# A change to a kernel

A Trainium2 kernel in Tile. Each change is traced through the code before it is run; then its result is given, and at the end why.

## The inputs

From the reference program:

~~~python
D_MODEL = 1024
BATCH = 1
SEQ = 1024
DEPTH = 1
MIX_WIDTH = D_MODEL
POOL_WIDTH = MIX_WIDTH // 2
POOL_WINDOWS = (2, 4, 8, 16)
N_POOL_GROUPS = len(POOL_WINDOWS)
POOL_GROUP_DIM = POOL_WIDTH // N_POOL_GROUPS
RET_WIDTH = MIX_WIDTH - POOL_WIDTH
RET_HEADS = 4
RET_HEAD_DIM = RET_WIDTH // RET_HEADS
RET_CHUNK = 128
ROPE_BASE = 10000.0
IN_WIDTH = POOL_WIDTH + 4 * RET_WIDTH
D_FF = 2816
EPS = 1e-6
kernel_name = "macaron_pool_retention_hybrid"
_drawn_inputs = setup_inputs
def setup_inputs(seed: int = 0) -> dict:
    key = jax.random.key(seed)
    ks = jax.random.split(key, 20)
    f32 = jnp.float32
    def nrm(k, shape, fan_in):
        return jax.random.normal(k, shape, f32) * (fan_in ** -0.5)
    def gain(k, shape):
        return 1.0 + 0.05 * jax.random.normal(k, shape, f32)
    L = DEPTH
    return {
        "x": jax.random.normal(ks[0], (BATCH, SEQ, D_MODEL), f32),
        "ffn1_norm": gain(ks[1], (L, D_MODEL)),
        "ffn1_w1": nrm(ks[2], (L, D_MODEL, D_FF), D_MODEL),
        "ffn1_w3": nrm(ks[3], (L, D_MODEL, D_FF), D_MODEL),
        "ffn1_w2": nrm(ks[4], (L, D_FF, D_MODEL), D_FF),
        "mix_norm": gain(ks[5], (L, D_MODEL)),
        "w_in": nrm(ks[6], (L, D_MODEL, IN_WIDTH), D_MODEL),
        "pool_w": nrm(ks[7], (L, N_POOL_GROUPS, POOL_GROUP_DIM, POOL_GROUP_DIM), POOL_GROUP_DIM),
        "pool_scale": gain(ks[8], (L, POOL_WIDTH)),
        "ret_norm": gain(ks[9], (L, RET_WIDTH)),
        "w_out": nrm(ks[10], (L, MIX_WIDTH, D_MODEL), MIX_WIDTH),
        "ffn2_norm": gain(ks[11], (L, D_MODEL)),
        "ffn2_w1": nrm(ks[12], (L, D_MODEL, D_FF), D_MODEL),
        "ffn2_w3": nrm(ks[13], (L, D_MODEL, D_FF), D_MODEL),
        "ffn2_w2": nrm(ks[14], (L, D_FF, D_MODEL), D_FF),
        "final_norm": gain(ks[15], (D_MODEL,)),
    }
def setup_inputs(seed=0):
    import zlib
    import numpy as np
    out = dict(_drawn_inputs(seed))
    spreads = {}
    factors = {'ret_norm': 3.411, 'ffn2_norm': 3.474}
    for name, (base, spread) in spreads.items():
        noise = np.random.default_rng([zlib.crc32(name.encode()), seed]).standard_normal(out[name].shape)
        drawn = base * np.exp(spread * noise) if base else spread * noise
        out[name] = __import__('jax').numpy.asarray(drawn.astype(out[name].dtype))
    for name, factor in factors.items():
        out[name] = (out[name] * factor).astype(out[name].dtype)
    return out
~~~

## The kernel

This version passes the check below.

~~~python
from contextlib import ExitStack
from itertools import chain
import concourse.bass as bass
import concourse.tile as tile
from concourse import mybir
from concourse._compat import with_exitstack
F32 = mybir.dt.float32
F32R = mybir.dt.float32r
AF = mybir.ActivationFunctionType
ALU = mybir.AluOpType
PSUM = bass.MemoryType.PSUM
DRAM = bass.MemoryType.DRAM
P = 128
T = 1024
D = 1024
FF = 2816
NK = D // P
NF = FF // P
HT = 512
EPS = 1e-6
HEADS = 4
WINDOWS = (2, 4, 8, 16)
CHUNKS = [list(range(a, b)) for a, b in ((0, 4), (4, 10), (10, 16), (16, 22))]
U = 512
PAD = 16
@with_exitstack
def block(ctx, tc, a):
    nc = tc.nc
    const = ctx.enter_context(tc.tile_pool(name="const", bufs=1))
    wp = ctx.enter_context(tc.tile_pool(name="wp", bufs=3))
    up = ctx.enter_context(tc.tile_pool(name="up", bufs=1))
    rp = ctx.enter_context(tc.tile_pool(name="rp", bufs=1))
    pp = ctx.enter_context(tc.tile_pool(name="pp", bufs=8, space=PSUM))
    dp = ctx.enter_context(tc.tile_pool(name="dp", bufs=1, space=DRAM))
    ones = const.tile([P, P], F32R, name="ones")
    raw = wp.tile([P, U], F32, name="raw", tag="raw")
    nc.vector.memset(raw[:, :P], 1.0)
    nc.scalar.copy(ones, raw[:, :P])
    cols = const.tile([P, 40], F32, name="cols")
    g_ffn1, g_mix, g_ffn2, g_fin = (cols[:, 8 * i:8 * i + 8] for i in range(4))
    g_ret, s_pool = cols[:, 32:36], cols[:, 36:40]
    invc = const.tile([P, 16], F32, name="invc")
    def ps(n=HT):
        t = pp.tile([P, HT], F32, name="ps", tag="ps")
        return t[:, :n]
    def split(src, hi, lo, lo_eng=None):
        nc.scalar.copy(hi, src)
        (lo_eng or nc.vector).tensor_tensor(out=lo, in0=src, in1=hi.bitcast(F32), op=ALU.subtract)
    early = {}
    def fetch(*key, into=None):
        if key not in early:
            raw = wp.tile([P, U], F32, name="raw", tag="raw")
            nc.sync.dma_start(out=raw, in_=a[key[0]][key[1:]])
            early[key] = into or tuple(wp.tile([P, U], F32R, name="w" + p, tag="w" + p) for p in "hl")
            split(raw, *early[key])
    def unit(*key, then=None):
        fetch(*key)
        if then:
            fetch(*then)
        return early.pop(key)
    def mm3(out, l, r, start, stop):
        (lh, ll), (rh, rl) = l, r
        nc.tensor.matmul(out, lh, rh, start=start, stop=False)
        nc.tensor.matmul(out, ll, rh, start=False, stop=False)
        nc.tensor.matmul(out, lh, rl, start=False, stop=stop)
    def cut(pair, *idx):
        return tuple(x[idx] for x in pair)
    def halves(n=2):
        return [slice(i * T // n, (i + 1) * T // n) for i in range(n)]
    HV = halves()
    class Norm:
        def __init__(self, tmp):
            self.tmp = tmp
            self.r = rp.tile([P, T], F32, name="r", tag="r")
        def add(self, x, sl, first):
            if first:
                nc.scalar.activation(self.r[:, sl], x, AF.Square)
                return
            sq = self.tmp.tile([P, HT], F32, name="sq", tag="t0", bufs=2)[:, :sl.stop - sl.start]
            nc.scalar.activation(sq, x, AF.Square)
            nc.vector.tensor_tensor(out=self.r[:, sl], in0=self.r[:, sl], in1=sq, op=ALU.add)
        def finish(self, sl, tmp=None):
            r = self.r[:, sl]
            s = (tmp or self.tmp).tile([P, HT], F32, name="rs", tag="t1", bufs=2)[:, :sl.stop - sl.start]
            for _ in rstd(r, D, r, s):
                pass
    def rstd(sq, n, r, s, eng=nc.vector):
        w = r.shape[-1]
        def t(tag, dt=F32):
            return rp.tile([P, HT], dt, name=tag, tag=tag)[:, :w]
        hi, lo = t("n0", F32R), t("n1", F32R)
        split(sq, hi, lo)
        yield
        o = ps(w)
        nc.tensor.matmul(o, ones, hi, start=True, stop=False)
        nc.tensor.matmul(o, ones, lo, start=False, stop=True)
        v = t("n2")
        nc.vector.tensor_scalar(out=v, in0=o, scalar1=1.0 / n, scalar2=EPS, op0=ALU.mult, op1=ALU.add)
        nc.scalar.activation(r, v, AF.Abs_reciprocal_sqrt)
        eng.tensor_tensor(out=s, in0=r, in1=r, op=ALU.mult)
        eng.tensor_tensor(out=s, in0=s, in1=v, op=ALU.mult)
        eng.tensor_scalar(out=s, in0=s, scalar1=-0.5, scalar2=1.5, op0=ALU.mult, op1=ALU.add)
        eng.tensor_tensor(out=r, in0=r, in1=s, op=ALU.mult)
    def u_tile(k, pool=up):
        return tuple(pool.tile([P, T], F32R, name=f"u{p}{k}", tag=f"u{p}{k}") for p in "hl")
    def scale_split(x, gain, hi, lo):
        nc.scalar.activation(hi, x, AF.Copy, scale=gain)
        nc.vector.scalar_tensor_tensor(
            out=lo, in0=x, scalar=gain, in1=hi.bitcast(F32), op0=ALU.mult, op1=ALU.subtract
        )
    def ffn(pool, x, u, r, w13, w2, norm, done, feed=None, after=None, last=False):
        keys, at, per = [], 0, U // P
        for fbs in CHUNKS:
            keys += [(w13, fb, w, kk) for fb in fbs for kk in range(2) for w in range(2)]
            keys += [(w2, at + i) for i in range(NK * len(fbs) // per)]
            at += NK * len(fbs) // per
        follow = dict(zip(keys, keys[1:] + [after]))
        def weights(*key):
            return unit(*key, then=follow[key])
        if feed:
            fetch(*keys[0])
            feed(0)
            follow[keys[0]] = None
        at = 0
        for ci, fbs in enumerate(CHUNKS):
            final = last and ci == len(CHUNKS) - 1
            g = {}
            for i, fb in enumerate(fbs):
                if last and i < 4:
                    g[fb] = u_tile(i)
                else:
                    g[fb] = tuple(pool.tile([P, T], F32R, name=f"g{p}{i}", tag=f"g{p}{i}") for p in "hl")
                acc = [[ps() for _ in HV] for _ in range(2)]
                for kk in range(2):
                    for w in range(2):
                        wu = weights(w13, fb, w, kk)
                        for k in range(4):
                            kb = 4 * kk + k
                            if feed and ci == i == w == 0 and kb < NK - 1:
                                feed(kb + 1)
                            st = cut(wu, slice(None), slice(k * P, k * P + P))
                            for h, sl in enumerate(HV):
                                mm3(acc[w][h], st, cut(u[kb], slice(None), sl), kb == 0, kb == NK - 1)
                    if norm:
                        norm.pop(0)()
                for h, sl in enumerate(HV):
                    s = pool.tile([P, HT], F32, name="s", tag="t0", bufs=2)
                    b = pool.tile([P, HT], F32, name="b", tag="t1", bufs=2)
                    nc.vector.tensor_tensor(out=s, in0=acc[0][h], in1=r[:, sl], op=ALU.mult)
                    nc.scalar.activation(s, s, AF.Silu)
                    nc.vector.tensor_tensor(out=b, in0=acc[1][h], in1=r[:, sl], op=ALU.mult)
                    nc.gpsimd.tensor_tensor(out=b, in0=s, in1=b, op=ALU.mult)
                    split(b, *cut(g[fb], slice(None), sl))
            tiles = [(d, fb) for d in range(NK) for fb in fbs]
            kept = {}
            def down(i):
                if i in kept:
                    return kept[i]
                if not final:
                    return weights(w2, at + i)
                if i < 3:
                    return unit(w2, at + i, then=(w2, at + i + 1) if i < 2 else None)
                if i % 2:
                    kept["u"] = u_tile(*[(4,), (5,), (6,), (7,), (0, ux)][(i - 3) // 2])
                fetch(w2, at + i, into=cut(kept["u"], slice(None), slice((i - 3) % 2 * U, (i - 3) % 2 * U + U)))
                kept[i] = unit(w2, at + i)
                return kept[i]
            runs = [[HV[0]], [slice(512, 768)], [slice(768, 1024)]] if final else [HV]
            for ri, sls in enumerate(runs):
                for i, (d, fb) in enumerate(tiles):
                    if i % per == 0:
                        wu = down(i // per)
                    if fb == fbs[0]:
                        acc = [ps(sl.stop - sl.start) for sl in sls]
                    st = cut(wu, slice(None), slice(i % per * P, i % per * P + P))
                    for o, sl in zip(acc, sls):
                        mm3(o, st, cut(g[fb], slice(None), sl), fb == fbs[0], fb == fbs[-1])
                    if fb != fbs[-1]:
                        continue
                    for o, sl in zip(acc, sls):
                        nc.vector.scalar_tensor_tensor(
                            out=x[d][:, sl], in0=o, scalar=0.5, in1=x[d][:, sl], op0=ALU.mult, op1=ALU.add
                        )
                        if ci == len(CHUNKS) - 1:
                            done(d, sl)
                    if final and (ri > 0 and d == 3 or d == NK - 1 and ri == len(runs) - 1):
                        done(None, runs[ri - 1 if d == 3 else ri][0])
            at += NK * len(fbs) // per
    h_dram = dp.tile([NK, P, T], F32, name="h_dram", tag="h_dram")
    f1 = tc.tile_pool(name="f1", bufs=1, reuse_waits="tile")
    pool = f1.__enter__()
    x = [pool.tile([P, T], F32, name=f"x{k}", tag=f"x{k}") for k in range(NK)]
    u = [u_tile(k) for k in range(NK)]
    n1 = Norm(pool)
    nc.scalar.dma_start(out=cols, in_=a["cols"])
    nc.scalar.dma_start(out=invc, in_=a["invc"])
    nc.sync.dma_start(out=x[0][:, HV[0]], in_=a["x"][0, :, HV[0]])
    def feed1(k):
        if k == 0:
            nc.sync.dma_start(out=x[0][:, HV[1]], in_=a["x"][0, :, HV[1]])
        for n in range(1, 3) if k == 0 else (2 * k + 1, 2 * k + 2):
            if n < NK:
                nc.sync.dma_start(out=x[n], in_=a["x"][n])
        for sl in HV:
            scale_split(x[k][:, sl], g_ffn1[:, k:k + 1], u[k][0][:, sl], u[k][1][:, sl])
    def norm1():
        for k in range(NK):
            for sl in HV:
                n1.add(x[k][:, sl], sl, k == 0)
        n1.finish(HV[0])
    um = []
    nm = [None]
    def done1(d, sl):
        if not um:
            um.extend(u_tile(k) for k in range(NK))
            nm[0] = Norm(pool)
        nc.gpsimd.dma_start(out=h_dram[d, :, sl], in_=x[d][:, sl])
        scale_split(x[d][:, sl], g_mix[:, d:d + 1], um[d][0][:, sl], um[d][1][:, sl])
        nm[0].add(x[d][:, sl], sl, d == 0)
    ffn(pool, x, u, n1.r, "f1_w13", "f1_w2", [norm1, lambda: n1.finish(HV[1])], done1, feed1, ("w_t", 3, 0))
    f1.__exit__(None, None, None)
    u, r = um, nm[0].r
    cr = tc.tile_pool(name="cr", bufs=1, reuse_waits="tile", side="right")
    cpool = cr.__enter__()
    ma = tc.tile_pool(name="ma", bufs=1, reuse_waits="tile")
    pool = ma.__enter__()
    cat = [None] * 8
    cosr = pool.tile([P, T], F32, name="cosr")
    sinr = pool.tile([P, T], F32, name="sinr")
    rcol = const.tile([P, NK], F32, name="rcol")
    r_dram = dp.tile([1, T], F32, name="r_dram", tag="r_dram")
    blks = [("w_t", b, kk) for b in (3, 2, 1, 0, 4, 8, 12, 5, 9, 13, 6, 10, 14, 7, 11, 15) for kk in range(2)]
    follow = dict(zip(blks, blks[1:] + [("w_o", 0, 1)]))
    follow["w_t", 12, 1] = ("w_v", 0, 0)
    follow["w_t", 14, 1] = ("w_v", 1, 0)
    def proj(blk, evac, late=None):
        acc = [ps() for _ in HV]
        for kk in range(2):
            wu = unit("w_t", blk, kk, then=follow["w_t", blk, kk])
            for k in range(4):
                kb = 4 * kk + k
                st = cut(wu, slice(None), slice(k * P, k * P + P))
                for h, sl in enumerate(HV):
                    mm3(acc[h], st, cut(u[kb], slice(None), sl), kb == 0, kb == NK - 1)
                if kb == 3 and late:
                    late()
                if kb < NK - 1:
                    yield
        for h, sl in enumerate(HV):
            evac(sl, acc[h])
        yield
    def run(gen, n=None):
        while n is None or n > 0:
            if next(gen, run) is run:
                return
            n = None if n is None else n - 1
    def proj_v(pair):
        vh = pool.tile([P, NK, 256], F32R, name="vh", tag="vh")
        vl = pool.tile([P, NK, 256], F32R, name="vl", tag="vl")
        for t0 in (0, 4):
            acc = [ps(256) for _ in range(4)]
            for q in range(4):
                last = ("w_t", 5 + 2 * pair, 0) if t0 else ("w_v", pair, 0)
                wu = unit("w_v", pair, q, then=("w_v", pair, q + 1) if q < 3 else last)
                for kb in (2 * q, 2 * q + 1):
                    rhs = cut(wu, slice(None), slice(kb % 2 * 256, kb % 2 * 256 + 256))
                    for i, o in enumerate(acc):
                        tb = t0 + i
                        mm3(o, cut(u[kb], slice(None), slice(tb * P, tb * P + P)), rhs, kb == 0, kb == NK - 1)
            for i, o in enumerate(acc):
                tb = t0 + i
                scale_split(o, rcol[:, tb:tb + 1], vh[:, tb], vl[:, tb])
        return vh, vl
    def rope(name):
        n = 2 if name == "q" else 1
        w, bufs = (HT, 3) if name == "q" else (T, 2)
        out = [
            tuple(pool.tile([P, w], F32R, name=name + p, tag=name + p, bufs=bufs) for p in "hl") for _ in range(n)
        ]
        todo = []
        def evac(sl, o):
            e = pool.tile([P, HT], F32, name="e", tag="e", bufs=2)
            f = pool.tile([P, HT], F32, name="f", tag="t1", bufs=2)
            nc.vector.tensor_tensor(out=e, in0=o, in1=cosr[:, sl], op=ALU.mult)
            nc.scalar.copy(f[0:64], o[64:128])
            nc.scalar.copy(f[64:128], o[0:64])
            nc.gpsimd.tensor_tensor(out=f, in0=f, in1=sinr[:, sl], op=ALU.mult)
            nc.gpsimd.tensor_tensor(out=e, in0=e, in1=f, op=ALU.add)
            todo.append((e, cut(out[0], slice(None), sl) if n == 1 else out[sl.start // HT]))
        def late():
            for e, pair in todo:
                split(e, *pair)
        return out, evac, late
    def gate():
        sg = pool.tile([P, T], F32, name="sg", tag="sg", bufs=2)
        def evac(sl, o):
            nc.vector.tensor_tensor(out=sg[:, sl], in0=o, in1=r[:, sl], op=ALU.mult)
            nc.scalar.activation(sg[:, sl], sg[:, sl], AF.Silu)
        return sg, evac
    acc, parts, decs = {}, {}, {}
    def scores(hd, h, j):
        if hd not in decs:
            decs[hd] = pool.tile([P, T], F32, name="dec", tag="dec", bufs=1)
            nc.sync.dma_start(out=decs[hd], in_=a["decay"][hd])
        q, k = qs[hd][h], ks[hd][0]
        at = max(0, j * P - h * HT)
        n, off = HT - at, h * HT + at - j * P
        s = ps(n)
        mm3(s, cut(k, slice(None), slice(j * P, j * P + P)), cut(q, slice(None), slice(at, HT)), True, True)
        e = pool.tile([P, HT], F32, name="p", tag="t0", bufs=2)[:, :n]
        ph = pool.tile([P, HT], F32R, name="ph", tag="ph", bufs=2)[:, :n]
        pl = pool.tile([P, HT], F32R, name="pl", tag="pl", bufs=2)[:, :n]
        nc.vector.tensor_tensor(out=e, in0=s, in1=decs[hd][:, off:off + n], op=ALU.mult)
        split(e, ph, pl)
        parts[hd, h, j] = (ph, pl), at
    def values(hd, h, j):
        if j == 0:
            acc[hd, h] = ps()
        p, at = parts.pop((hd, h, j))
        vs = slice(hd % 2 * P, hd % 2 * P + P)
        mm3(acc[hd, h][:, at:], cut(vs_of[hd // 2], slice(None), j, vs), p, j == 0, j == 4 * h + 3)
    def close(hd, h):
        if h == 0:
            if hd == HEADS - 1:
                cat[4 + hd] = u_tile(7)
            else:
                cat[4 + hd] = tuple(cpool.tile([P, T], F32R, name=f"c{p}{hd}") for p in "hl")
        sl, o = HV[h], acc.pop((hd, h))
        eng = nc.vector if hd == HEADS - 1 and h else nc.gpsimd
        sq, y, ro = (pool.tile([P, HT], F32, name=n, tag=n, bufs=1) for n in ("sq", "y", "ro"))
        nc.scalar.activation(sq, o, AF.Square)
        nc.vector.scalar_tensor_tensor(
            out=y, in0=o, scalar=g_ret[:, hd:hd + 1], in1=sgs[hd][:, sl], op0=ALU.mult, op1=ALU.mult
        )
        yield from rstd(sq, P, ro, sq, eng)
        eng.tensor_tensor(out=y, in0=y, in1=ro, op=ALU.mult)
        yield
        split(y, *cut(cat[4 + hd], slice(None), sl))
    pool_dram = dp.tile([4, P, T], F32, name="pool_dram", tag="pool_dram")
    wpu = unit("pool_w")
    def pool_in(gi):
        w = WINDOWS[gi]
        t = pool.tile([P, PAD + T], F32, name="pu", tag="vh")
        nc.vector.memset(t[:, 0:PAD], 0.0)
        out = []
        def evac(sl, o):
            nc.vector.tensor_tensor(out=t[:, PAD + sl.start:PAD + sl.stop], in0=o, in1=r[:, sl], op=ALU.mult)
            if sl is not HV[-1]:
                return
            cur, step = t, 1
            for lv in range(gi + 1):
                nxt = pool.tile([P, PAD + T], F32, name="pw", tag=("vl", "dec")[lv % 2])
                lo = 2 << lv
                nc.vector.tensor_tensor(
                    out=nxt[:, lo:], in0=cur[:, lo:], in1=cur[:, lo - step:PAD + T - step], op=ALU.add
                )
                cur, step = nxt, step * 2
            x, s = t[:, PAD:], cur[:, PAD:]
            nc.vector.tensor_tensor(out=s[:, :w], in0=s[:, :w], in1=invc[:, :w], op=ALU.mult)
            nc.vector.tensor_tensor(out=x[:, :w], in0=s[:, :w], in1=x[:, :w], op=ALU.subtract)
            nc.vector.scalar_tensor_tensor(
                out=x[:, w:], in0=s[:, w:], scalar=1.0 / w, in1=x[:, w:], op0=ALU.mult, op1=ALU.subtract
            )
            hi, lo = tuple(pool.tile([P, T], F32R, name="e" + p, tag="k" + p, bufs=2) for p in "hl")
            split(x, hi, lo)
            out.extend((hi, lo))
        return out, evac
    def pool_out(gi, e):
        for h, sl in enumerate(HV):
            o = ps()
            mm3(o, cut(wpu, slice(None), slice(gi * P, gi * P + P)), cut(e, slice(None), sl), True, True)
            s = pool.tile([P, HT], F32, name="po", tag="t0", bufs=2)
            nc.scalar.activation(s, o, AF.Copy, scale=s_pool[:, gi:gi + 1])
            nc.gpsimd.dma_start(out=pool_dram[gi, :, sl], in_=s)
    es = {}
    begun = []
    for n, gi in enumerate((3, 2, 1, 0)):
        es[gi], ev = pool_in(gi)
        begun.append(proj(gi, ev))
        run(begun[-1], NK - 1)
        if n < 2:
            nm[0].finish(HV[n], pool)
        if n > 0:
            run(chain(*begun))
            begun = []
        if n == 1:
            nc.sync.dma_start(out=cosr, in_=a["cos"])
            nc.sync.dma_start(out=sinr, in_=a["sin"])
            nc.gpsimd.tensor_tensor(out=cosr, in0=cosr, in1=r, op=ALU.mult)
            nc.gpsimd.tensor_tensor(out=sinr, in0=sinr, in1=r, op=ALU.mult)
            nc.sync.dma_start(out=r_dram, in_=r[0:1, :])
            nc.sync.dma_start(out=rcol, in_=r_dram.rearrange("o (c p) -> p (o c)", p=P))
    qs, ks, sgs, vs_of = {}, {}, {}, {}
    def heads_proj(hd):
        qs[hd], eq, late = rope("q")
        yield from proj(4 + hd, eq)
        ks[hd], ek, late_k = rope("k")
        yield from proj(8 + hd, ek, late)
        sgs[hd], eg = gate()
        yield from proj(12 + hd, eg, late_k)
    first = heads_proj(0)
    pool_out(3, es[3])
    run(first, NK)
    pool_out(2, es[2])
    run(first, NK)
    pool_out(1, es[1])
    run(first)
    vs_of[0] = proj_v(0)
    pool_out(0, es[0])
    wo = {}
    def w_out(d, kbs, then=None):
        if d not in wo:
            wo[d] = [ps() for _ in HV], {}
        acc, wus = wo[d]
        for kb in kbs:
            if kb // 4 != wus.get("at"):
                wus["at"], wus["w"] = kb // 4, unit("w_o", d, kb // 4, then=then if kb == kbs[-1] else None)
            st = cut(wus["w"], slice(None), slice(kb % 4 * P, kb % 4 * P + P))
            first = not wus.get("begun")
            wus["begun"] = True
            for h, sl in enumerate(HV):
                mm3(acc[h], st, cut(cat[kb], slice(None), sl), first, kb == kbs[-1] and kb == order[-1])
            yield
        wus.pop("at")
    order = (4, 5, 0, 1, 2, 3, 6, 7)
    def pool_back():
        for gi in range(4):
            cat[gi] = u_tile(gi)
            for sl in HV:
                raw = wp.tile([P, U], F32, name="raw", tag="raw")
                nc.sync.dma_start(out=raw, in_=pool_dram[gi, :, sl])
                split(raw, cat[gi][0][:, sl], cat[gi][1][:, sl])
                yield
    steps = [(hd, h, j) for hd in range(HEADS) for h in range(2) for j in range(4 * (h + 1))]
    closing = []
    scores(*steps[0])
    for i, (hd, h, j) in enumerate(steps):
        if h == j == 0:
            if hd < 3:
                fill = heads_proj(hd + 1)
            else:
                back = pool_back()
                fill = chain(*(w_out(d, kbs) for kbs in (order[:2], order[2:7]) for d in range(2)))
        if i + 1 < len(steps):
            scores(*steps[i + 1])
        run(fill, 2 if hd < 3 else 1)
        if hd == 3:
            run(back, 2)
        values(hd, h, j)
        closing = [(due + 2, c) if due == i and not run(c, 1) else (due, c) for due, c in closing]
        if j == 4 * h + 3:
            closing = [(i + 2, close(hd, h))] + [c for c in closing if c[0] > i]
            run(closing[0][1], 1)
            if h:
                run(fill)
                if hd == 1:
                    vs_of[1] = proj_v(1)
    fill = w_out(2, order[:7])
    for _, c in reversed(closing):
        run(fill, 3)
        run(c)
    run(fill)
    ma.__exit__(None, None, None)
    ux = ctx.enter_context(tc.tile_pool(name="ux", bufs=1, reuse_waits="tile"))
    f2 = ctx.enter_context(tc.tile_pool(name="f2", bufs=1, reuse_waits="tile"))
    y = [f2.tile([P, 2, T], F32, name=f"y{k}", tag=f"y{k}") for k in range(NK // 2)]
    x = [y[k // 2][:, k % 2] for k in range(NK)]
    for k in range(NK):
        nc.gpsimd.dma_start(out=x[k], in_=h_dram[k])
    u = [u_tile(k, up if 4 <= k < 7 else ux) for k in range(NK)]
    n2 = Norm(f2)
    for d in range(NK):
        run(w_out(d, order[7:] if d < 3 else order, ("f2_w13", 0, 0, 0) if d == NK - 1 else None))
        for h, sl in enumerate(HV):
            nc.vector.tensor_tensor(out=x[d][:, sl], in0=wo[d][0][h], in1=x[d][:, sl], op=ALU.add)
            scale_split(x[d][:, sl], g_ffn2[:, d:d + 1], u[d][0][:, sl], u[d][1][:, sl])
            n2.add(x[d][:, sl], sl, d == 0)
    cr.__exit__(None, None, None)
    pool = ctx.enter_context(tc.tile_pool(name="f3", bufs=1, reuse_waits="tile", side="right"))
    nf = [None]
    def done2(d, sl):
        if nf[0] is None:
            nf[0] = Norm(pool)
        if d is not None:
            nf[0].add(x[d][:, sl], sl, d == 0)
            return
        nf[0].finish(sl)
        for k in range(NK):
            nc.vector.scalar_tensor_tensor(
                out=x[k][:, sl], in0=x[k][:, sl], scalar=g_fin[:, k:k + 1], in1=nf[0].r[:, sl],
                op0=ALU.mult, op1=ALU.mult,
            )
            if k % 2:
                nc.sync.dma_start(out=a["out"][k - 1:k + 1, :, sl].rearrange("k p t -> p k t"), in_=y[k // 2][:, :, sl])
    ffn(pool, x, u, n2.r, "f2_w13", "f2_w2", [lambda sl=sl: n2.finish(sl) for sl in HV], done2, last=True)
def _tables(np):
    f = np.float32
    half = 64
    inv = f(1.0) / (f(10000.0) ** (np.arange(0, P, 2, dtype=f) / f(P)))
    ang = np.arange(T, dtype=f)[:, None] * inv[None, :]
    cos, sin = np.cos(ang).astype(f).T, np.sin(ang).astype(f).T
    cos2 = np.concatenate([cos, cos], 0)
    sin2 = np.concatenate([-sin, sin], 0)
    lg = np.log1p(-np.exp2(f(-5.0) - np.arange(HEADS, dtype=f))).astype(f).astype(np.float64)
    rel = np.arange(T)[None, :] - np.arange(P)[:, None]
    dec = np.exp(lg[:, None, None] * np.maximum(rel, 0)[None]) * (rel >= 0)[None] * float(P) ** -0.5
    invc = np.tile((1.0 / np.arange(1, 17)).astype(f)[None], (P, 1))
    return cos2, sin2, dec.astype(f), invc
def _arrange(np, i):
    c = np.ascontiguousarray
    def lhs(w):
        k, n = w.shape
        return c(w.reshape(2, 4, P, n // P, P).transpose(3, 0, 2, 1, 4).reshape(n // P, 2, P, U))
    def w13(w1, w3):
        return c(np.stack([lhs(w1), lhs(w3)], 1))
    def w2(w):
        b = w.reshape(NF, P, NK, P)
        out = []
        for fbs in CHUNKS:
            t = b[fbs].transpose(2, 0, 1, 3).reshape(-1, P, P)
            out.append(t.reshape(-1, 4, P, P).transpose(0, 2, 1, 3).reshape(-1, P, U))
        return c(np.concatenate(out, 0))
    w_in = i["w_in"][0]
    pool, q, k, v, g = (w_in[:, 512 * j:512 * j + 512] for j in range(5))
    wt = np.concatenate([lhs(pool), lhs(q), lhs(k), lhs(g)], 0)
    wv = v.reshape(4, 2, P, 2, 256).transpose(3, 0, 2, 1, 4).reshape(2, 4, P, U)
    colv = lambda z: z.reshape(-1, P).T
    cols = np.concatenate(
        [colv(i[n]) for n in ("ffn1_norm", "mix_norm", "ffn2_norm", "final_norm", "ret_norm", "pool_scale")], 1
    )
    cos2, sin2, dec, invc = _tables(np)
    return {
        "x": c(i["x"][0].T.reshape(NK, P, T)),
        "cols": c(cols),
        "f1_w13": w13(i["ffn1_w1"][0], i["ffn1_w3"][0]),
        "f1_w2": w2(i["ffn1_w2"][0]),
        "w_t": c(wt),
        "w_v": c(wv),
        "pool_w": c(i["pool_w"][0].transpose(1, 0, 2).reshape(P, 512)),
        "w_o": lhs(i["w_out"][0]),
        "f2_w13": w13(i["ffn2_w1"][0], i["ffn2_w3"][0]),
        "f2_w2": w2(i["ffn2_w2"][0]),
        "cos": c(cos2),
        "sin": c(sin2),
        "decay": c(dec),
        "invc": c(invc),
    }
def kernel(**inputs):
    import numpy as np
    import concourse.bacc as bacc
    from concourse.bass_utils import run_bass_kernel_spmd
    arrays = _arrange(np, {n: np.asarray(v) for n, v in inputs.items()})
    nc = bacc.Bacc("TRN2", target_bir_lowering=False, num_devices=1)
    args = {
        n: nc.dram_tensor(f"in_{n}", v.shape, mybir.dt.from_np(v.dtype), kind="ExternalInput").ap()
        for n, v in arrays.items()
    }
    args["out"] = nc.dram_tensor("out_y", (NK, P, T), F32, kind="ExternalOutput").ap()
    with tile.TileContext(nc) as tc:
        block(tc, args)
    r = run_bass_kernel_spmd(nc, [{f"in_{n}": v for n, v in arrays.items()}], core_ids=[0])
    y = r.results[0]["out_y"]
    return np.ascontiguousarray(y.reshape(D, T).T).reshape(1, T, D)
~~~

## The check

Each version is built for the chip and then run in the instruction-level simulator with its race detector on. The run must end, and the outputs must be finite and agree with the reference within bounds. A version can fail by a data race, a semaphore race, a deadlock, NaN or inf, wrong values, a read of memory that it has not written, or a refusal by the build. The simulator fills memory that was never written with NaN and refuses most reads of bytes that still belong to an earlier tile. Tile gives a tile its slot at its first write; tiles of one tag take their slots in the order in which the code first writes them, while other ready work may be reordered; a deadlock over slots is found when the kernel is built. The race detector takes semaphore waits and drains, with what follows from them, as order. Queue order serves between TensorE's matmuls and transposes, except in the row-tile case below; on another engine it does not order a compute instruction's write after an earlier compute instruction's read, whatever the distance. It also counts as data races, when nothing orders them, two engines on one PSUM bank and 32-partition quadrant, reads included; two matmuls from different row tiles of one tiling mode into one bank and quadrant; and two Pool instructions in which different Q7 cores both read or both write the same 16 partitions, the cores being counted from each operand's start partition. A wait on an engine's compute instruction covers its earlier compute instructions. Most reads of SBUF or PSUM bytes last written under another tensor's name are refused, padding included.

## Change 1, to the kernel above

~~~diff
--- before.py
+++ after.py
@@ -80,21 +80,20 @@
             nc.scalar.activation(sq, x, AF.Square)
             nc.vector.tensor_tensor(out=self.r[:, sl], in0=self.r[:, sl], in1=sq, op=ALU.add)
         def finish(self, sl, tmp=None):
-            r = self.r[:, sl]
-            s = (tmp or self.tmp).tile([P, HT], F32, name="rs", tag="t1", bufs=2)[:, :sl.stop - sl.start]
-            for _ in rstd(r, D, r, s):
+            for _ in rstd(self.r[:, sl], D, tmp or self.tmp):
                 pass
-    def rstd(sq, n, r, s, eng=nc.vector):
+    def rstd(r, n, pool, eng=nc.vector):
         w = r.shape[-1]
         def t(tag, dt=F32):
             return rp.tile([P, HT], dt, name=tag, tag=tag)[:, :w]
         hi, lo = t("n0", F32R), t("n1", F32R)
-        split(sq, hi, lo)
+        split(r, hi, lo)
         yield
         o = ps(w)
         nc.tensor.matmul(o, ones, hi, start=True, stop=False)
         nc.tensor.matmul(o, ones, lo, start=False, stop=True)
         v = t("n2")
+        s = pool.tile([P, HT], F32, name="rs", tag="t1", bufs=2)[:, :w]
         nc.vector.tensor_scalar(out=v, in0=o, scalar1=1.0 / n, scalar2=EPS, op0=ALU.mult, op1=ALU.add)
         nc.scalar.activation(r, v, AF.Abs_reciprocal_sqrt)
         eng.tensor_tensor(out=s, in0=r, in1=r, op=ALU.mult)
@@ -138,6 +137,8 @@
                             kb = 4 * kk + k
                             if feed and ci == i == w == 0 and kb < NK - 1:
                                 feed(kb + 1)
+                                if kb in (1, 2):
+                                    fetch(*keys[kb])
                             st = cut(wu, slice(None), slice(k * P, k * P + P))
                             for h, sl in enumerate(HV):
                                 mm3(acc[w][h], st, cut(u[kb], slice(None), sl), kb == 0, kb == NK - 1)
@@ -198,9 +199,8 @@
     def feed1(k):
         if k == 0:
             nc.sync.dma_start(out=x[0][:, HV[1]], in_=a["x"][0, :, HV[1]])
-        for n in range(1, 3) if k == 0 else (2 * k + 1, 2 * k + 2):
-            if n < NK:
-                nc.sync.dma_start(out=x[n], in_=a["x"][n])
+        for n in range(1 if k == 0 else k + 2, min(k + 3, NK)):
+            nc.sync.dma_start(out=x[n], in_=a["x"][n])
         for sl in HV:
             scale_split(x[k][:, sl], g_ffn1[:, k:k + 1], u[k][0][:, sl], u[k][1][:, sl])
     def norm1():
@@ -242,7 +242,7 @@
                 st = cut(wu, slice(None), slice(k * P, k * P + P))
                 for h, sl in enumerate(HV):
                     mm3(acc[h], st, cut(u[kb], slice(None), sl), kb == 0, kb == NK - 1)
-                if kb == 3 and late:
+                if kb == 5 and late:
                     late()
                 if kb < NK - 1:
                     yield
@@ -327,12 +327,12 @@
                 cat[4 + hd] = tuple(cpool.tile([P, T], F32R, name=f"c{p}{hd}") for p in "hl")
         sl, o = HV[h], acc.pop((hd, h))
         eng = nc.vector if hd == HEADS - 1 and h else nc.gpsimd
-        sq, y, ro = (pool.tile([P, HT], F32, name=n, tag=n, bufs=1) for n in ("sq", "y", "ro"))
-        nc.scalar.activation(sq, o, AF.Square)
+        y, ro = (pool.tile([P, HT], F32, name=n, tag=n, bufs=b) for n, b in (("y", 2), ("ro", 1)))
+        nc.scalar.activation(ro, o, AF.Square)
         nc.vector.scalar_tensor_tensor(
             out=y, in0=o, scalar=g_ret[:, hd:hd + 1], in1=sgs[hd][:, sl], op0=ALU.mult, op1=ALU.mult
         )
-        yield from rstd(sq, P, ro, sq, eng)
+        yield from rstd(ro, P, pool, eng)
         eng.tensor_tensor(out=y, in0=y, in1=ro, op=ALU.mult)
         yield
         split(y, *cut(cat[4 + hd], slice(None), sl))
@@ -408,21 +408,23 @@
     vs_of[0] = proj_v(0)
     pool_out(0, es[0])
     wo = {}
-    def w_out(d, kbs, then=None):
-        if d not in wo:
-            wo[d] = [ps() for _ in HV], {}
-        acc, wus = wo[d]
+    early_kb, rest = (4, 5), (0, 1, 2, 3, 6)
+    calls = [(d, kbs) for kbs in (early_kb, rest) for d in range(2)]
+    calls += [(d, range(7)) for d in (2, 3)] + [(d, (7,)) for d in range(4)] + [(d, range(NK)) for d in range(4, NK)]
+    plan = [("w_o", d, n) for d, kbs in calls for n in dict.fromkeys(kb // 4 for kb in kbs)] + [("f2_w13", 0, 0, 0)]
+    def w_out(d, kbs):
+        begun = d in wo
+        if not begun:
+            wo[d] = [ps() for _ in HV]
+        at = None
         for kb in kbs:
-            if kb // 4 != wus.get("at"):
-                wus["at"], wus["w"] = kb // 4, unit("w_o", d, kb // 4, then=then if kb == kbs[-1] else None)
-            st = cut(wus["w"], slice(None), slice(kb % 4 * P, kb % 4 * P + P))
-            first = not wus.get("begun")
-            wus["begun"] = True
+            if kb // 4 != at:
+                at, wu = kb // 4, unit(*plan.pop(0), then=plan[0])
+            st = cut(wu, slice(None), slice(kb % 4 * P, kb % 4 * P + P))
             for h, sl in enumerate(HV):
-                mm3(acc[h], st, cut(cat[kb], slice(None), sl), first, kb == kbs[-1] and kb == order[-1])
+                mm3(wo[d][h], st, cut(cat[kb], slice(None), sl), not begun, kb == NK - 1)
+            begun = True
             yield
-        wus.pop("at")
-    order = (4, 5, 0, 1, 2, 3, 6, 7)
     def pool_back():
         for gi in range(4):
             cat[gi] = u_tile(gi)
@@ -440,25 +442,28 @@
                 fill = heads_proj(hd + 1)
             else:
                 back = pool_back()
-                fill = chain(*(w_out(d, kbs) for kbs in (order[:2], order[2:7]) for d in range(2)))
+                fill = chain(*(w_out(*call) for call in calls[:4]))
         if i + 1 < len(steps):
             scores(*steps[i + 1])
+        if hd == 3:
+            run(back, 1)
         run(fill, 2 if hd < 3 else 1)
-        if hd == 3:
-            run(back, 2)
         values(hd, h, j)
-        closing = [(due + 2, c) if due == i and not run(c, 1) else (due, c) for due, c in closing]
+        for c in closing:
+            if c[0][0] == i:
+                run(c[1], 1)
+                c[0].pop(0)
+        closing = [c for c in closing if c[0]]
         if j == 4 * h + 3:
-            closing = [(i + 2, close(hd, h))] + [c for c in closing if c[0] > i]
-            run(closing[0][1], 1)
+            closing.append(([i + 2, i + (5 if hd < 2 or not h else 6)], close(hd, h)))
+            run(closing[-1][1], 1)
             if h:
                 run(fill)
                 if hd == 1:
                     vs_of[1] = proj_v(1)
-    fill = w_out(2, order[:7])
-    for _, c in reversed(closing):
-        run(fill, 3)
-        run(c)
+    fill = chain(w_out(*calls[4]), w_out(*calls[5]))
+    run(fill, 3)
+    run(closing[0][1])
     run(fill)
     ma.__exit__(None, None, None)
     ux = ctx.enter_context(tc.tile_pool(name="ux", bufs=1, reuse_waits="tile"))
@@ -470,9 +475,9 @@
     u = [u_tile(k, up if 4 <= k < 7 else ux) for k in range(NK)]
     n2 = Norm(f2)
     for d in range(NK):
-        run(w_out(d, order[7:] if d < 3 else order, ("f2_w13", 0, 0, 0) if d == NK - 1 else None))
+        run(w_out(*calls[6 + d]))
         for h, sl in enumerate(HV):
-            nc.vector.tensor_tensor(out=x[d][:, sl], in0=wo[d][0][h], in1=x[d][:, sl], op=ALU.add)
+            nc.vector.tensor_tensor(out=x[d][:, sl], in0=wo[d][h], in1=x[d][:, sl], op=ALU.add)
             scale_split(x[d][:, sl], g_ffn2[:, d:d + 1], u[d][0][:, sl], u[d][1][:, sl])
             n2.add(x[d][:, sl], sl, d == 0)
     cr.__exit__(None, None, None)
~~~

### Trace

1. Hunks in order.
- `finish`/`rstd`: `r` is input and output; scratch `s` is allocated inside `rstd`, tag "t1", bufs=2.
- `ffn`: extra `fetch(*keys[kb])` at kb 1, 2; tags "raw", "wh", "wl" (bufs=3).
- `feed1`: new schedule for the x loads.
- `proj`: `late()` moves from kb 3 to kb 5; tags "e", "qh/ql", "kh/kl".
- `close`: "sq" dropped, "y" gets bufs=2, `ro` holds the squares.
- `w_out`: a `plan` list with prefetch; new start/stop flags.
- Step loop: `back` advances once per step, before `fill`; new due steps for `close`.
- Tail: d=2 and d=3 accumulate inside "ma", so four accumulator pairs are live on tag "ps" (bufs=8).
- Final loop: `calls[6 + d]`.

2. `rstd`. `split(r, hi, lo)` reads `r` before `activation(r, v, Abs_reciprocal_sqrt)` overwrites it; the write depends on `v`, which comes from matmuls on `hi` and `lo`. `s` is first written by `s = r*r` and last read by `r = r*s` in the same stage. In `close`, `ro` is written by Square before the split reads it. `y` replaces the 2 KiB of "sq", so space is level.

3. `feed1`. k=0 loads 1, 2; k=1 loads 3; k=2 loads 4; k=5 loads 7; k=6 gives `range(8, 8)`. Each x[k] is loaded before feed1(k) reads it, all eight once.

4. `fetch(*keys[kb])`. The condition `ci == i == w == 0` holds for kk=0 (kb 0..3) and kk=1 (kb 4..6). keys[1] = (0, w1, kk0) and keys[2] = (0, w0, kk1) are fetched at kb 1, 2. With keys[0] that fills three "wh" slots. Is a fourth needed too early? `weights(keys[1])` prefetches keys[2], already in `early`. `weights(keys[2])` prefetches keys[3], needing the slot of keys[0], whose readers are the kb 0..3 matmuls, already issued. The three slots suffice.

5. `late` at kb 5. The q `e` tiles (2 slots) are split at kb 5 of the k projection; the k evac that reuses them comes after kb 7. `sl`-half q tiles have bufs=3: q(hd+1) needs the slot of q(hd) half 0. `heads_proj` yields 8 per projection, two per step. `late` for q runs in the 14th next, in step index 6, which is h=1, j=2. Half 0 of q(hd) was last read by `scores(hd, 0, 3)` at index 2. `late_k` runs at next 22, index 10; k(hd+1) takes the second of two slots and is read by `scores(hd+1, 0, 0)` issued at index 11, before `run(fill, 2)` of that index but after index 10. The order holds by one step.

6. `plan` against call order. calls[0..1] = (d, (4,5)) give n=1; calls[2..3] give n=0 then 1; calls[4..5] `range(7)` give 0, 1; calls[6..9] give 1; calls[10..13] give 0, 1. `w_out` pops in this order. `unit(*plan.pop(0), then=plan[0])` evaluates the pop first, so `then` is the following key; the last is ("f2_w13", 0, 0, 0). The first key ("w_o", 0, 1) was prefetched by `follow`. One prefetch at a time holds at most two or three "wh" slots. Is a repeated key served stale? `early.pop(key)` removes it, so it is fetched anew. Each d covers all eight kb; `start` is `not begun`, `stop` is at kb 7, which comes last.

7. `cat` availability for hd=3 (i=36..47). Fill nexts: i=36..39 are kb 4, 5 for d 0, 1; i=40..44 are d=0, kb 0, 1, 2, 3, 6; i=45..47 are d=1, kb 0..2. `back` writes cat[0] at 36, 37; cat[1] at 38, 39; cat[2] at 40, 41; cat[3] at 42, 43, ahead of `run(fill, 1)` at 43, which reads it. All 8 trips finish by 43.
Dues: close(hd, 0) begins at 12hd+3, dues +5, +8. close(hd, 1) begins at 12hd+11, dues 12hd+13 and +16 (hd<2) or +17 (hd=2). cat[5]: close(1,1) ends at 28, before 37. cat[6]: close(2,0) ends at 32, close(2,1) at 41, before the read at 44. close(3,0): begins 39, dues 41, 44. At i=41 both close(2,1) and close(3,0) run one stage each; the two `y` tiles use two slots. `ro` (1 slot): close(2,1) last reads it in stage 2 at 37, before 39. Each third `run(c, 1)` executes the final split, then meets the end. After the loop only close(3,1) remains as `closing[0]`.
`cat[7] = u_tile(7)` is written at 44; u[7] was last read by the hd=3 projections, finished at 35.

8. PSUM in the loop for hd=3. wo[0] is first written at 36, wo[1] at 38: 4 banks held until the final loop. Besides them: the values accumulator(s), a score tile or two, and the `rstd` `o`. At 40: acc(3,1), the score tile, and acc(3,0) already read in stage 1 at 39. At most 4+4; each of those is released by DVE/ACT reads not behind later matmuls. The passing code held the same two pairs, and the count here stays within eight.

9. Tail PSUM. At i=47 stage 1 of close(3,1) reads acc(3,1), releasing it. `run(fill)` ends d=1. Then `run(fill, 3)` starts d=2: wo[2], banks 5–6 of 8. `run(closing[0][1])` takes `o = ps(w)`, the seventh, released after `tensor_scalar(out=v, in0=o...)`. `run(fill)` finishes d=2 and starts d=3: wo[3] needs two. Tiles of one tag are first written in code order, so `o` gets its slot before wo[3]. wo[3][0] takes the eighth slot; wo[3][1] takes the slot of `o` once `v` is computed, which depends only on the `ones` matmuls and the earlier split. All eight banks are then held by wo[0..3].

10. Who releases them? The final loop, d=0: `w_out(0, (7,))` needs no new bank, reads cat[7] (written by the final split of close(3,1)), and the add reads wo[0]. That add needs x[0], in `f2` tiles loaded after "ma" exits. Does anything in "ma" wait on those banks? The "ma" work is complete once close(3,1) ends, and step 9 gave it its bank. `scale_split` writes u[d]: u[0..3] and u[7] in `ux`, u[4..6] in `up` (tags last read by the projections), so cat[0..3] and cat[7] are untouched. `n2.add` uses "t0" in f2 and tag "r", whose earlier tile was last read by gate(3). d=4 asks `ps()` twice, freed by the d=0 adds, which precede it in code. `n2.finish` runs later in `ffn`. No cycle forms.

11. Weight slots in the tail: at d=3 `range(7)` the current unit (3,1) and prefetch (0,1) are live, the third slot waits on (3,0), whose matmuls precede. Those matmuls need wo[3], granted in step 9. This closes too.

12. Operands: no new engine/memory pairing; Pool in `rstd` touches `s`, `ro`, `v`, all SBUF. Groups reopened without `start` stay in their own banks.

13. Weighing. No uninitialised read, index slip or slot cycle was found. The riskiest new access is wo[3] filling the eighth bank; it is closed by `run(closing[0][1])` standing before `run(fill)`, so `o` is served first. Next is the read of cat[3] at i=43, closed by `run(back, 1)` preceding `run(fill, ...)`. The version is expected to pass; a slot deadlock at build is the residual risk.

Verdict before the run: it passes the check (chance of passing: 80 in 100).

### Result

The version read memory that it had not written, or went out of bounds.

~~~text
RuntimeError: Attempt to read data for sbuf tensor x7_89 (id: 17) accessed memory that's uninitialized
~~~

## Trying a fix

The message says that an instruction read the SBUF tensor `x7_89` (id 17) before anything wrote it; 89 is likely a suffix of the name. `x[7]` is the last of the eight input tiles. In the first block of `ffn`, the w=0 pass at kk=0 calls `feed(1)` to `feed(4)`. After w=1, and before kk=1, `norm.pop(0)()` runs `norm1`, whose `n1.add` squares every `x[k]`. The changed range loads tiles 1, 2, 3, 4, 5, 6 by `feed1(4)` and leaves tile 7 to `feed1(5)`, called at kb=4. The old schedule had loaded tile 7 in `feed1(3)`. All eight loads must stand before `norm1`. Letting `feed1(4)` load both 6 and 7 does that and leaves the other calls one load or none, whereas moving `norm1` would also disturb its finish.

~~~diff
--- before.py
+++ after.py
@@ -200,5 +200,5 @@
         if k == 0:
             nc.sync.dma_start(out=x[0][:, HV[1]], in_=a["x"][0, :, HV[1]])
-        for n in range(1 if k == 0 else k + 2, min(k + 3, NK)):
+        for n in range(1 if k == 0 else k + 2, NK if k == 4 else min(k + 3, NK - 1)):
             nc.sync.dma_start(out=x[n], in_=a["x"][n])
         for sl in HV:
~~~

The calls now load 1 and 2, then 3, 4, 5, then 6 and 7, and from k=5 the range is empty, so each tile is written once before both `norm1` and its own `feed1`. No tile or slot is added. The remaining risk is a fault that the early stop hid, as in the new stages of `close`. A recount of them found no fault, so a pass is likely. Chance of passing: 87 in 100.

The patched version passed the check.

The run confirms that the last x load now stands before `norm1`; it was not run on a chip. The patch cures the fault and adds no wait beyond that of `norm1` for the load of x7. It gives up one step of the new stagger: x7 is loaded with x6. Loading x7 in `feed1(3)` would also do. "leaves the other calls one load or none" is false: `feed1(0)` loads x1, x2 and half of x0. Each untouched hunk is not proven alone.

## Why change 1 failed

Dependencies follow traced order, so every load of an x tile must be traced before its first reader, wherever that reader stands; `feed1(k)` is the first reader only of the tiles that it reaches before `norm1` does. The callback is popped inside the `kk` loop, after the `w` loop. Before the change, `(2 * k + 1, 2 * k + 2)` ran far enough ahead to protect it.

A chip would be harmed too (not run): squares of stale SBUF bytes would enter `n1.r` in place of those of the missing tile, and `r` scales both FFN1 products.

The trace in hindsight. Step 3 stopped short: "Each x[k] is loaded before feed1(k) reads it, all eight once." That is true, but it took `feed1` for the first reader of each x tile. No step visited `norm1` or the position of `if norm: norm.pop(0)()`.

Step 4 had already noted that the feed condition covers "kk=0 (kb 0..3) and kk=1 (kb 4..6)". Setting that beside the indentation of the pop places `feed(5)` after the callback.

Step 13's "No uninitialised read" is therefore false. The slot and due counts in steps 5 and 7 hold on recount. The PSUM and slot lines that the trace held to be the residual risk are unchanged in the patched version, which passed.

To carry over. When a change moves the writes of tiles, list every reader of each tile, including callbacks such as `norm1` that fire partway through the loop nest. Check for each tile that the bytes are written, in traced order, before the first instruction that reads them.
